# Chunked recurrent mixer layer followed by paged latent attention, prefill and decode

A Trainium2 kernel in raw Bass, and a series of changes to it. Each change is traced through the code, then its result is given.

Each engine runs its own program, and named semaphores order the engines; `then` raises a semaphore and waits for it on the same engine, while `mark` only raises it. The mixer loops over 8 head pairs: the tensor engine writes chunk products into the four banks of `bk`, and the vector engine masks them into `MM` and `Mab` in SBUF and builds the starting matrices `Tt` and `Tm`. Five levels then refine a block-triangular inverse: `level_z` forms a product in bank 0 that is masked into `Zt`, and `level_t` forms products in banks 2 and 1 that are subtracted from `Tt` and `Tm`. A scan over 8 chunks carries the state `S`, and `norm` finishes the pair, reusing the bytes of `Zt` and `Tm` as `yc` and `ysq`. After the pairs come the decode rows, the output projection and the attention over latent caches.

## The inputs

The reference program's inputs, by name, type and shape:

~~~text
x_prompt: float32 [1, 512, 1024]
x_sample: float32 [8, 1, 1024]
c_prompt: float32 [1, 1024]
c_sample: float32 [8, 1024]
state_wkv: float32 [1, 8, 16, 64, 64]
state_shift: float32 [1, 8, 1024]
cache_kv_latent: float32 [160, 128, 256]
cache_k_rope: float32 [160, 128, 64]
page_table: int32 [8, 16]
ada_w: float32 [2, 1024, 3072]
ada_b: float32 [2, 3072]
norm_pre: float32 [2, 1024]
norm_post: float32 [2, 1024]
a_mu: float32 [1, 6, 1024]
a_w_in: float32 [1, 4, 1024, 1024]
a_w0: float32 [1, 1024]
a_w1: float32 [1, 1024, 64]
a_w2: float32 [1, 64, 1024]
a_a0: float32 [1, 1024]
a_a1: float32 [1, 1024, 64]
a_a2: float32 [1, 64, 1024]
a_k_k: float32 [1, 1024]
a_k_a: float32 [1, 1024]
a_r_k: float32 [1, 16, 64]
a_gn_w: float32 [1, 1024]
a_gn_b: float32 [1, 1024]
a_w_out: float32 [1, 1024, 1024]
kv_ada_w: float32 [1024, 2048]
kv_ada_b: float32 [2048]
kv_norm: float32 [1024]
kv_w_a: float32 [1024, 320]
kv_a_norm: float32 [256]
kv_w_b: float32 [256, 8, 256]
b_w_in: float32 [1, 1024, 1408]
b_q_norm: float32 [1, 384]
b_w_q: float32 [1, 384, 8, 192]
b_w_out: float32 [1, 1024, 1024]
~~~

## The kernel

This version passes the check below. Parts that the changes do not touch are left out, as marked.

~~~python
from contextlib import ExitStack
import numpy as np
import concourse.bass as bass
from concourse import mybir
F32 = mybir.dt.float32
I32 = mybir.dt.int32
ALU = mybir.AluOpType
ACT = mybir.ActivationFunctionType
AX_X = mybir.AxisListType.X
P = 128
D = 1024
KT = D // P
T = 512
NS = 8
N = T + NS
HALF = N // 2
HD = 64
PAIRS = D // P
C = 64
NCH = T // C
TT = T // P
BLK = 2 * TT
LEVELS = (2, 4, 8, 16, 32)
NLEV = len(LEVELS)
LORA = 64
GN_EPS = 64e-5
EPS = 1e-6
H = 8
NOPE = 128
ROPE = 64
QL = 384
QT = QL // P
KVL = 256
ROPE_THETA = 10000.0
SCALE = float(NOPE + ROPE) ** -0.5
PAGE = 128
NPAGES = 16
NPHYS = 160
PAST = NPAGES * PAGE
NEG = -1e30
(V_PRE0, V_PRE1, V_POST0, V_POST1, V_MU, V_W0, V_A0, V_KK, V_KA, V_RK, V_GNW, V_GNB, V_KVN) = (
    0, 1, 2, 3, 4, 10, 11, 12, 13, 14, 15, 16, 17)
NVEC = 18
ADA_COLS = 512
ADA_GROUPS = 8 * D // ADA_COLS
ADA_MT = ADA_COLS // P
MOD_TILES = 8 * KT
M_SH0, M_SC0, M_G0, M_SH1, M_SC1, M_G1, M_SHK, M_SCK = (KT * i for i in range(8))
E05 = float(np.exp(np.float32(-0.5)))
U_R, U_K, U_V, U_G, U_W, U_A, U_SS, U_BO, U_TV, U_TB = range(10)
NUSE = 10
ARENA = 9580
def build(nc, d, o):
    ctx = ExitStack()
    with ctx:
        def sb(name, shape, dt=F32):
            return ctx.enter_context(nc.sbuf_tensor(name, shape, dt))
        def sem(name):
            return ctx.enter_context(nc.semaphore(name))
        ring = sb("ring", [P, 3, 4096])
        R0 = sb("R0", [P, KT, N])
        R1 = sb("R1", [P, KT, N])
        R2 = sb("R2", [P, KT, N])
        XM = sb("XM", [P, 4, KT, N])
        vecs = sb("vecs", [P, NVEC, KT])
        ident = sb("ident", [P, P])
        ones = sb("ones", [P, P])
        cT = sb("cT", [P, KT, 1 + NS])
        adab = sb("adab", [P, MOD_TILES])
        mod = sb("mod", [P, MOD_TILES, 1 + NS])
        A0 = sb("A0", [P, KT, 1 + NS])
        decbuf = sb("decbuf", [P, 8, PAIRS, NS])
        arena = sb("arena", [P, ARENA])
        def cutter(flat, size):
            used = [0]
            def cut(n):
                a = flat[:, used[0]:used[0] + n]
                used[0] += n
                assert used[0] <= size, (used[0], size)
                return a
            return cut
        cutA = cutter(arena, ARENA)
        cutX = cutter(ring[:, 2, :], 4096)
        cut0 = cutter(R0[:, :, :].rearrange("p a b -> p (a b)"), KT * N)
        cut2 = cutter(R2[:, :, :].rearrange("p a b -> p (a b)"), KT * N)
        maskM = cutA(256)
        lowm = cutA(C)
        lv1 = cutA(2 * C).rearrange("p (a t) -> p a t", a=2)
        lvm = cutA(NLEV * C).rearrange("p (l t) -> p l t", l=NLEV)
        id64 = cutA(C)
        bones = cutA(P)
        scanm = cutA(N)
        omka, nw0, na0 = cutA(KT), cutA(KT), cutA(KT)
        lhid = cutA(N)
        lora2 = cutA(2 * P).rearrange("p (s e) -> p s e", s=2)
        stat = arena[:, ARENA - N:ARENA]
        SAx = cutA(192)
        rhs = cutA(P)
        S = cutA(P)
        stmp = cutA(P)
        Sout = rhs
        AR = [cutA(2 * T).rearrange("p (c a t) -> p c a t", c=NCH, a=2) for _ in range(2)]
        Vx = [cutA(TT * 192).rearrange("p (c x) -> p c x", c=TT) for _ in range(2)]
        BK = [cutA(2 * T).rearrange("p (a c j) -> p a c j", a=2, c=TT) for _ in range(2)]
        pc = cutA(2 * NCH).rearrange("p (s c) -> p s c", s=2)
        MM = cutX(BLK * 256).rearrange("p (b q t) -> p b q t", b=BLK, q=4)
        Mab, Tm, Tt, Zt = (cutX(BLK * C).rearrange("p (b t) -> p b t", b=BLK) for _ in range(4))
        rT, kT, vT, bT, kmT = (cut0(N) for _ in range(5))
        wa = cut0(2 * N).rearrange("p (a n) -> p a n", a=2)
        sg, aT = wa[:, 0, :], wa[:, 1, :]
        cum, cumx = cut2(N), sg
        ecum, einv = cut0(N), cut2(N)
        kkT, sqk = cut2(N), cut2(N)
        tmb = sqk
        gT = [cut2(N) for _ in range(2)]
        bon = [cut2(N) for _ in range(2)]
        Bt, Kt_ = cutA(T), cutA(T)
        yc = Zt.rearrange("p b t -> p (b t)")
        ysq = Tm.rearrange("p b t -> p (b t)")
        lora1 = ring[:, 2, 0:KT * P].rearrange("p (k e) -> p k e", k=KT)
        shin = ring[:, 2, KT * P:KT * P + KT * NS].rearrange("p (k n) -> p k n", k=KT)
        shout = ring[:, 2, 1200:1200 + KT * (1 + NS)].rearrange("p (k n) -> p k n", k=KT)
        pj = ctx.enter_context(nc.psum_tensor("pj", [P, 2, 2, 512], F32))
        bk = ctx.enter_context(nc.psum_tensor("bk", [P, 4, 512], F32))
        pjs = [pj[:, s, :, 0:HALF] for s in range(2)]
        def two(ap):
            return ap.rearrange("p (a n) -> p a n", a=2)
        Sd = XM[:, 0, :, :].rearrange("p k n -> p (k n)")[:, 0:HD * HD].rearrange("p (i j) -> p i j", i=HD)
        Wd1 = XM[:, 1, :, :].rearrange("p k n -> p (k n)")[:, 0:HD * HD].rearrange("p (i j) -> p i j", i=HD)
        Wd2 = XM[:, 2, :, :].rearrange("p k n -> p (k n)")[:, 0:HD * HD].rearrange("p (i j) -> p i j", i=HD)
        cut0b = cutter(R2[:, :, :].rearrange("p a b -> p (a b)"), KT * N)
        dturn = cut0b(6 * P).rearrange("p (q j) -> p q j", q=6)
        dq = cut0b(6 * HD).rearrange("p (q j) -> p q j", q=6)
        sa = cut0b(HD)
        yd = cut0b(HD)
        bst, bag, rsd = cut0b(6), cut0b(2), cut0b(1)
        ydt = cut0b(P)
        Y = XM[:, 3, :, :]
        GATE = XM[:, 3, :, :]
        HN = XM[:, 1, :, :]
        HK = XM[:, 2, :, :]
        H1 = XM[:, 0, :, :]
        SQ = R2[:, :, :]
        QN = XM[:, 2, :, :]
        R2g = R2[:, :, :].rearrange("p a b -> p (a b)")
        QP = R2g[:, 0:4 * N].rearrange("p (i n) -> p i n", i=4)
        UV = R2g[:, 4 * N:4 * N + 2048].rearrange("p (a e) -> p a e", a=2)
        KN = XM[:, 1, :, :].rearrange("p k n -> p (k n)")[:, 0:H * T].rearrange("p (h t) -> p h t", h=H)
        VN = XM[:, 0, :, :].rearrange("p k n -> p (k n)")[:, 0:TT * D].rearrange("p (t e) -> p t e", t=TT)
        OG = QN
        cutB = cutter(arena, ARENA)
        kvn = cutB(5 * 384).rearrange("p (t e) -> p t e", t=5)
        ckvT = cutB(2 * N).rearrange("p (a n) -> p a n", a=2)
        kpeT = cutB(N)
        qa = cutB(QT * N).rearrange("p (a n) -> p a n", a=QT)
        cosT, sinT = cutB(N), cutB(N)
        cosN, sinN = cutB(5 * ROPE).rearrange("p (t e) -> p t e", t=5), cutB(5 * ROPE).rearrange("p (t e) -> p t e", t=5)
        kvg = cutB(KVL)
        qng = cutB(QT)
        st = cutB(N)
        kss = cutB(8)
        rtmp = cutB(N)
        qlat = cutB(2 * H * NS).rearrange("p (a h s) -> p a h s", a=2, h=H)
        A1 = cutB(KT * 9).rearrange("p (k n) -> p k n", k=KT)
        rt64 = cutB(ROPE)
        qpd = cutB(H * NS).rearrange("p (h s) -> p h s", h=H)
        olat = cutB(2 * H * NS).rearrange("p (a h s) -> p a h s", a=2, h=H)
        causal = cutB(P)
        mx, nmx, den = cutB(4), cutB(4), cutB(4)
        scb = cutB((NPAGES + 1) * H).rearrange("p (g h) -> p g h", g=NPAGES + 1)
        dmx, dmg, dsum, drc = cutB(H), cutB(H), cutB(H), cutB(H)
        PN = rtmp[:, 0:T]
        PTb = st[:, 0:T].rearrange("p (b q) -> p b q", b=TT)
        ckr = kvg
        R1g = R1[:, :, :].rearrange("p a b -> p (a b)")
        CKg = [R1g[:, 0:4096], ring[:, 0, :], ring[:, 1, :]]
        CRg = [ring[:, 2, i * 1024:(i + 1) * 1024] for i in range(3)]
        CK = [x.rearrange("p (t c) -> p t c", t=NPAGES) for x in CKg]
        CR = [x.rearrange("p (t c) -> p t c", t=NPAGES) for x in CRg]
        qag = qa.rearrange("p a n -> p (a n)")
        KC = [x.rearrange("p (a k) -> p a k", a=2) for x in (ring[:, 2, 3072:4096], qag[:, 0:1024])]
        KR = [decbuf[:, :, :, :].rearrange("p a b c -> p (a b c)")[0:ROPE], qag[0:ROPE, 1024:1536]]
        WO = [ring[:, 1, :], R1g[:, 0:4096]]
        ptab = sb("ptab", [P, NS], I32)
        pidx = sb("pidx", [P, NS], I32)
        prow = sb("prow", [P, 1])
        s_const = sem("constants_loaded")
        s_mask = sem("masks_loaded")
        s_x = sem("x_loaded")
        s_ada = [sem("ada_group_loaded0"), sem("ada_group_loaded1")]
        s_ada_mm = sem("ada_products_done")
        s_ada_out = sem("ada_tiles_stored")
        s_sq = sem("squares_ready")
        s_ss = sem("square_sums_done")
        s_ms = sem("mean_squares_ready")
        s_rstd = sem("rstd_ready")
        s_xm = sem("mixed_input_ready")
        s_l1 = sem("lora1_loaded")
        s_hid = sem("lora_hidden_products")
        s_hida = sem("lora_hidden_by_act")
        s_hidr = sem("lora_hidden_ready")
        s_shout = sem("shift_rows_ready")
        s_store = sem("outputs_stored")
        s_dve, s_act, s_pool = sem("dve_steps"), sem("act_steps"), sem("pool_steps")
        s_pw = [sem("pair_weights_loaded0"), sem("pair_weights_loaded1")]
        s_pjm = sem("projection_slot_filled")
        s_ra = sem("projection_slot_read_by_act")
        s_rd = sem("projection_slot_read_by_dve")
        s_pa = sem("pair_factors_by_act")
        s_pd = sem("pair_factors_by_dve")
        s_pp = sem("pair_factors_by_pool")
        s_M = sem("chunk_products_done")
        s_Me = sem("chunk_products_masked")
        s_Z = sem("inverse_z_product")
        s_Ze = sem("inverse_z_stored")
        s_T = sem("inverse_t_product")
        s_Te = sem("inverse_t_stored")
        s_sc = sem("scan_products")
        s_sce = sem("scan_operand_stored")
        s_Se = sem("state_updated")
        s_gna = sem("group_norm_by_act")
        s_gnd = sem("group_norm_centered")
        s_gnp = sem("group_norm_sums")
        s_yT = sem("mixer_tile_ready")
        s_So = sem("state_transposed")
        s_Soa = sem("state_out_ready")
        s_Sst = sem("state_out_stored")
        s_zero = sem("padding_cleared")
        s_zp = sem("pair_vectors_ready")
        s_xr = sem("x_loaded_again")
        s_w = [sem(f"weights_loaded{i}") for i in range(3)]
        s_wu = sem("weights_used")
        s_adb = sem("later_ada_tiles_stored")
        s_dt = sem("decode_factors_turned")
        s_dta = sem("decode_factors_stored")
# ... lines 236 to 295 left out
        SI = {key: n for n, key in enumerate(stream)}
        NST = len(stream)
        B_Q, B_PE, B_K, B_V, B_L = 11, 19, 27, 35, 43
        NSTEP = TT * H
        def scored(n):
            return 5 * (n // TT) + n % TT + 1
        def used(n):
            name, g = stream[n]
            if name == "ada":
                return s_wu, n + 1
            return {"w_out": (s_om, 4 * g + 4), "kv_w_a": (s_kvm, 5), "b_w_in": (s_bm, QT + 4 * g),
                    "w_q": (s_bm, B_K if g else B_PE), "uk": (s_bm, B_L + 1)}[name]
# ... lines 308 to 310 left out
            def mark(ins, s=None):
                s = own if s is None else s
                count[id(s)] = count.get(id(s), 0) + 1
                ins.then_inc(s, 1)
                return s, count[id(s)]
            def then(ins, s=None):
                eng.wait_ge(*mark(ins, s))
            return then, mark
        def store_state(sp, m):
            sp.wait_ge(s_Soa, m + 1)
            for h in range(2):
                sp.dma_start(o["wkv_p"][2 * m + h], Sout[h * HD:(h + 1) * HD, h * HD:(h + 1) * HD]).then_inc(s_Sst, 16)
        @block.sync
        def _(sp):
            for name, dst in (("ident", ident[:, :]), ("ones", ones[:, :]), ("vecs", vecs[:, :, :]),
                              ("adab", adab[:, :]), ("cT", cT[:, :, :])):
                sp.dma_start(dst, d[name]).then_inc(s_const, 16)
            sp.dma_start(R0[:, :, :], d["xT"]).then_inc(s_x, 16)
            for g in range(6):
                if g >= 2:
                    sp.wait_ge(s_ada_mm, g - 1)
                sp.dma_start(ring[:, g % 2, :], d["ada"][g]).then_inc(s_ada[g % 2], 16)
            for m in range(PAIRS):
                if m < 2:
                    sp.wait_ge(s_ada_mm, 5 + m)
# ... lines 336 to 339 left out
                if m >= 2:
                    store_state(sp, m - 2)
            store_state(sp, PAIRS - 2)
            store_state(sp, PAIRS - 1)
            sp.wait_ge(s_yT, PAIRS)
            sp.wait_ge(s_pp, 3 * PAIRS)
            sp.wait_ge(s_pa, 4 * PAIRS)
            sp.dma_start(R0[:, :, :], d["xT"]).then_inc(s_xr, 16)
            sp.dma_start(Sd, d["Sd"]).then_inc(s_sd, 16)
# ... lines 349 to 363 left out
            sp.wait_ge(s_y, 16)
            sp.wait_ge(s_Sst, 32 * PAIRS)
            sp.wait_ge(s_store, 16)
            sp.wait_ge(s_dso, 16)
            sp.wait_ge(s_kvo, 160)
        @block.scalar
        def _(act):
            then, mark = counter(act, s_act)
            A = nc.scalar.activation
            nc.scalar.preload_act_table_set("natural_log_exp_and_others")
            for name, dst in (("scanm", scanm), ("maskM", maskM), ("lowm", lowm), ("lv1", lv1), ("lvm", lvm),
                              ("id64", id64), ("bones", bones)):
                act.dma_start(dst, d[name]).then_inc(s_mask, 16)
            act.dma_start(lora1, d["lora1"]).then_inc(s_l1, 16)
            act.dma_start(shin, d["shiftT"]).then_inc(s_l1, 16)
# ... lines 379 to 439 left out
            def scan(m, ch):
                pr = slice((ch % 2) * C, (ch % 2) * C + C)
                n = 4 * (NCH * m + ch)
                act.wait_ge(s_sc, n + 1)
                if ch == 0 and m >= 1:
                    act.wait_ge(s_Sst, 32 * m)
                mark(A(rhs[pr], bk[pr, 3, 0:P], ACT.Copy, scale=-1.0), s_sce)
                act.wait_ge(s_sc, n + 2)
                mark(A(SAx[pr].rearrange("p (h x) -> p h x", x=HD)[:, 0:3:2, :],
                       bk[pr, 0, 0:P].rearrange("p (h x) -> p h x", h=2), ACT.Identity), s_sce)
# ... lines 450 to 459 left out
            for part in ("r", "k", "v", "g", "wa", "kk", "cum", "tv", "tb"):
                prep(0, part)
            for m in range(PAIRS):
                more = m + 1 < PAIRS
                if more:
                    for part in ("r", "k", "v", "g", "wa"):
# ... lines 466 to 475 left out
                if more:
                    prep(m + 1, "tb")
            act.wait_ge(s_yT, PAIRS)
            act.wait_ge(s_pp, 3 * PAIRS)
            act.wait_ge(s_Sst, 32 * PAIRS)
            for name, dst in (("cosT", cosT), ("sinT", sinT), ("cosN", cosN), ("sinN", sinN), ("kvg", kvg),
                              ("qng", qng), ("causal", causal), ("prow", prow[:, :])):
                act.dma_start(dst, d[name]).then_inc(s_cb, 16)
            act.dma_start(ptab[:, :], d["page_table"]).then_inc(s_pt, 16)
            def ada(n):
                g = stream[n][1]
                act.wait_ge(s_wu, n + 1)
                for t in range(ADA_MT):
                    mark(A(mod[:, ADA_MT * g + t, :], bk[:, n % 2, 9 * t:9 * t + 9], ACT.Identity,
                           bias=adab[:, ADA_MT * g + t:ADA_MT * g + t + 1]), s_adb)
            def turn_factors():
                act.wait_ge(s_dt, 1)
                mark(A(dturn[0:HD, 0:4, :], pj[0:HD, 0, 0, :].rearrange("p (q j) -> p q j", q=4), ACT.Identity))
                then(A(dturn[0:HD, 4:6, :], pj[0:HD, 0, 1, 0:256].rearrange("p (q j) -> p q j", q=2), ACT.Identity))
                for hp in range(2):
                    act.dma_start(dq[hp * HD:(hp + 1) * HD], dturn[0:HD, :, hp * HD:(hp + 1) * HD]).then_inc(s_dq, 16)
# ... lines 497 to 509 left out
            def out_tiles(layer):
                for t in range(KT):
                    act.wait_ge(s_om, KT * layer + t + 1)
                    mark(A(two(SQ[:, t, :]), pjs[t % 2], ACT.Square), s_nq)
                    mark(A(two(Y[:, t, :]), pjs[t % 2], ACT.Identity), s_oa)
            nn = [0]
            def rstd(x):
                nn[0] += 1
                act.wait_ge(s_nd, nn[0])
                then(A(x, x, ACT.Ln))
                mark(A(x, x, ACT.Exp, scale=-0.5), s_na)
# ... lines 521 to 570 left out
            def row_exp(n):
                w = (n % TT + 1) * P
                act.wait_ge(s_sd1, n + 1)
                act.wait_ge(s_pt1, n)
                mark(A(PN[:, 0:w], bk[:, 0, 0:w], ACT.Exp, scale=SCALE, bias=nmx[:, 0:1], accum_out=den[:, 0:1]), s_sa1)
            def rows_turned(n):
                w = (n % TT + 1) * P
                act.wait_ge(s_pt1, n + 1)
                act.wait_ge(s_po, n)
                mark(A(PTb[:, 0:n % TT + 1, :], bk[:, 1, 0:w].rearrange("p (b q) -> p b q", q=P), ACT.Identity), s_pa1)
            def cache_turned(n):
                act.wait_ge(s_kt, n + 1)
                if n >= 2:
                    act.wait_ge(s_ds, scored(n - 2))
                mark(A(KC[n % 2], pj[:, 0, :, :], ACT.Identity), s_kta)
            def decode_exp(s):
                act.wait_ge(s_dsd, 3 * s + 2)
                mark(A(scb, scb, ACT.Exp, scale=SCALE), s_dsa)
# ... lines 589 to 601 left out
        def _(pe):
# ... lines 603 to 674 left out
            def turn_v(m):
                pe.wait_ge(s_rd, 3 * m + 2)
                for t in range(TT):
                    last = tr(pj[:, 0, 0, t * P:(t + 1) * P], vT[:, t * P:(t + 1) * P], ident[:, :])
                last.then_inc(s_pjm, 1)
            def turn_bk(m):
                pe.wait_ge(s_pd, 4 * m + 4)
                pe.wait_ge(s_rd, 3 * m + 3)
                for a, x in ((0, cum), (1, sqk)):
                    for t in range(TT):
                        last = tr(pj[:, 1, a, t * P:(t + 1) * P], x[:, t * P:(t + 1) * P], ident[:, :])
                last.then_inc(s_pjm, 1)
            def chunk_products(m):
                v = m % 2
                pe.wait_ge(s_pd, 4 * m + 4)
                if m >= 1:
                    pe.wait_ge(s_yT, m)
                    pe.wait_ge(s_Soa, m)
                for half in range(2):
                    for h in range(2):
                        r = slice(h * HD, (h + 1) * HD)
                        for u in range(4):
                            t, cp = 2 * half + u // 2, u % 2
                            ch = 2 * t + cp
                            for a, x in ((0, Bt), (1, Kt_)):
                                c0 = (u // 2) * 256 + a * P
                                last = mm(bk[cp * C:(cp + 1) * C, 2 * half + h, c0:c0 + P], x[r, ch * C:(ch + 1) * C],
                                          AR[v][r, ch, :, :].rearrange("p a t -> p (a t)"), start=True, stop=True)
                        last.then_inc(s_M, 1)
                pe.wait_ge(s_Me, 5 * m + 2)
                for h in range(2):
                    r = slice(h * HD, (h + 1) * HD)
                    for ch in range(NCH):
                        t, cp = ch // 2, ch % 2
                        last = mm(bk[cp * C:(cp + 1) * C, h, t * C:(t + 1) * C], AR[v][r, ch, 0, :],
                                  Bt[r, ch * C:(ch + 1) * C], start=True, stop=True)
                last.then_inc(s_M, 1)
            def blocks(out, lhsT, rhs_):
                for b in range(BLK):
                    for cp in range(2):
                        r = slice(cp * C, (cp + 1) * C)
                        last = mm(bk[r, out, b * C:(b + 1) * C], lhsT[r, b, :], rhs_[r, b, :], start=True, stop=True)
                return last
            def level_z(m, l):
                pe.wait_ge(s_Te, (NLEV + 1) * m + l + 1)
                blocks(0, Mab, Tt).then_inc(s_Z, 1)
            def level_t(m, l):
                pe.wait_ge(s_Ze, NLEV * m + l + 1)
                blocks(2, Tm, Zt).then_inc(s_T, 1)
                if l < NLEV - 1:
                    blocks(1, Zt, Tm).then_inc(s_T, 1)
            def scan(m, ch):
                v = m % 2
                t, cp = ch // 2, ch % 2
                pr = slice(cp * C, (cp + 1) * C)
                n = NCH * m + ch
                both = lambda x: x.rearrange("p (h x) -> p h x", x=HD)[:, 0:3:2, :]
                pe.wait_ge(s_Se, n + m + 1)
                if ch == 0:
                    pe.wait_ge(s_Te, (NLEV + 1) * (m + 1))
                mm(bk[pr, 3, 0:P], AR[v][:, ch, 0, :], S, start=True, stop=False)
                for h in range(2):
                    last = mm(bk[pr, 3, h * HD:(h + 1) * HD], MM[pr, h * TT + t, 2, :],
                              Vx[v][pr, t, h * P:h * P + HD], start=False, stop=(h == 1))
                last.then_inc(s_sc, 1)
                pe.wait_ge(s_sce, 2 * n + 1)
                for h in range(2):
                    last = mm(bk[pr, 0, h * HD:(h + 1) * HD], Tt[pr, h * TT + t, :], rhs[pr, h * HD:(h + 1) * HD],
                              start=True, stop=True)
                last.then_inc(s_sc, 1)
                pe.wait_ge(s_sce, 2 * n + 2)
                mm(bk[:, 1, 0:P], BK[v][pr, 0, t, :], both(SAx[pr]), start=True, stop=False)
                mm(bk[:, 1, 0:P], BK[v][pr, 1, t, :], both(Vx[v][pr, t, :]), start=False, stop=True).then_inc(s_sc, 1)
                y = bk[:, 2, ch * C:(ch + 1) * C]
                mm(y, S, AR[v][:, ch, 1, :], start=True, stop=False)
                for h in range(2):
                    mm(y, SAx[pr, h * HD:h * HD + P], MM[pr, h * TT + t, 1, :], start=False, stop=False)
                    last = mm(y, Vx[v][pr, t, h * HD:h * HD + P], MM[pr, h * TT + t, 3, :],
                              start=False, stop=(h == 1))
                last.then_inc(s_sc, 1)
            def norm(m):
                pe.wait_ge(s_gna, 3 * m + 1)
                mm(bk[:, 0, :], bones, yc, start=True, stop=True).then_inc(s_gnp, 1)
                pe.wait_ge(s_Se, (NCH + 1) * (m + 1))
                tr(bk[:, 3, 0:P], S, ident[:, :]).then_inc(s_So, 1)
                pe.wait_ge(s_gna, 3 * m + 2)
                mm(bk[:, 1, :], bones, ysq, start=True, stop=True).then_inc(s_gnp, 1)
            pe.wait_ge(s_mask, 112)
            for e in range(4):
                project(0, e)
            lora(0, 0)
            lora(0, 1)
            head_sums(0, 0)
            head_sums(0, 1)
            turn_v(0)
            turn_bk(0)
            for m in range(PAIRS):
                more = m + 1 < PAIRS
                chunk_products(m)
                if more:
                    project(m + 1, 0)
                for l in range(NLEV):
                    level_z(m, l)
                    if more:
# ... lines 779 to 794 left out
            def arrived(n):
                pe.wait_ge(s_w[n % 3], 16 * (n // 3 + 1))
            pe.wait_ge(s_yT, PAIRS)
            pe.wait_ge(s_Soa, PAIRS)
            pe.wait_ge(s_pp, 3 * PAIRS)
            for q in range(6):
                last = tr(pj[0:HD, 0, q // 4, (q % 4) * P:(q % 4 + 1) * P], decbuf[:, q, :, :].rearrange("p m s -> p (m s)"),
# ... lines 802 to 816 left out
            def sums(src, k, last):
                for a in range(2):
                    i = mm(bk[:, 2 + a, 0:HALF], ones[:, :], src[:, k, a * HALF:(a + 1) * HALF], start=(k == 0), stop=last)
                return i
# ... lines 821 to 856 left out
            def kv_turn(t):
                c = P if t < TT else NS
                pe.wait_ge(s_kvn, t + 1)
                pe.wait_ge(s_kvs, t)
                pe.wait_ge(s_nd, 2)
                for a in range(3):
                    last = tr(bk[:, 2, a * c:(a + 1) * c], kvn[0:c, t, a * P:(a + 1) * P], ident[0:c, 0:c])
                last.then_inc(s_kvt, 1)
# ... lines 865 to 942 left out
            def scores(n):
                h, q = n // TT, n % TT
                r = slice((h % 2) * ROPE, (h % 2 + 1) * ROPE)
                w = (q + 1) * P
                qs = slice(q * P, (q + 1) * P)
                pe.wait_ge(s_sa1, n)
                mm(bk[:, 0, 0:w], QN[:, h, qs], KN[:, h, 0:w], start=True, stop=False)
                mm(bk[:, 0, 0:w], QP[r, h // 2, qs], kpeT[r, 0:w], start=False, stop=True).then_inc(s_sm, 1)
            def turn_rows(n):
                pe.wait_ge(s_sd2, n + 1)
                pe.wait_ge(s_pa1, n)
                for b in range(n % TT + 1):
                    last = tr(bk[:, 1, b * P:(b + 1) * P], PN[:, b * P:(b + 1) * P], ident[:, :])
                last.then_inc(s_pt1, 1)
            def row_values(n):
                h, q = n // TT, n % TT
                pe.wait_ge(s_pa1, n + 1)
                if q == 0:
                    pe.wait_ge(s_pog, h)
                for b in range(q + 1):
                    last = mm(bk[:, 2, q * P:(q + 1) * P], VN[:, b, h * P:(h + 1) * P], PTb[:, b, :], start=(b == 0), stop=(b == q))
                last.then_inc(s_po, 1)
# ... lines 965 to 1032 left out
        def _(pool):
            then, mark = counter(pool, s_pool)
            G = nc.gpsimd
# ... lines 1036 to 1041 left out
            then(G.memset(Vx[1][:, :, HD:2 * HD], 0.0), s_zero)
            for m in range(PAIRS):
                v = m % 2
                col = lambda n: vecs[:, n, m:m + 1]
# ... lines 1046 to 1067 left out
            def reduce_max(s_):
                pool.wait_ge(s_dsd, 3 * s_ + 1)
                mark(G.partition_all_reduce(dmg, dmx, P, bass.bass_isa.ReduceOp.max), s_dsp)
            pool.wait_ge(s_pidx, 1)
            pool.wait_ge(s_bm, B_L + 1)
            def gather(s_):
                off = bass.IndirectOffsetOnAxis(ap=pidx[:, s_:s_ + 1], axis=0)
                G.indirect_dma_start(CKg[s_ % 3], None, d["cache_c"], off).then_inc(s_ck[s_ % 3], 16)
                G.indirect_dma_start(CRg[s_ % 3], None, d["cache_r"], off).then_inc(s_ck[s_ % 3], 16)
# ... lines 1077 to 1084 left out
        def _(dve):
            then, mark = counter(dve, s_dve)
            V = nc.vector
            dve.wait_ge(s_const, 80)
            def ada(g):
                dve.wait_ge(s_ada_mm, g + 1)
                mark(V.tensor_tensor(mod[:, ADA_MT * g:ADA_MT * (g + 1), :],
                                     bk[:, g % 2, 0:36].rearrange("p (t n) -> p t n", n=9),
                                     adab[:, ADA_MT * g:ADA_MT * (g + 1)].unsqueeze(2).to_broadcast([P, ADA_MT, 9]),
                                     ALU.add), s_ada_out)
# ... lines 1095 to 1112 left out
            then(V.tensor_copy(shout, R1[:, :, T - 1:N]), s_shout)
            mark(V.tensor_tensor(R2[:, :, 1:T], R1[:, :, 0:T - 1], R1[:, :, 1:T], ALU.subtract))
            mark(V.tensor_scalar(R2[:, :, 0:1], R1[:, :, 0:1], -1.0, None, ALU.mult))
            dve.wait_ge(s_l1, 32)
            then(V.tensor_tensor(R2[:, :, T:N], shin, R1[:, :, T:N], ALU.subtract))
            for n, (e, dst) in enumerate(((4, 0), (5, 1), (2, 2), (3, 3), (0, 0), (1, 1))):
                if n >= 4:
                    dve.wait_ge(s_hid, n - 3)
                for k in range(KT):
                    last = V.scalar_tensor_tensor(XM[:, dst, k, :], R2[:, k, :], vecs[:, V_MU + e, k:k + 1],
                                                  R1[:, k, :], ALU.mult, ALU.add)
                    if k < KT - 1:
# ... lines 1125 to 1128 left out
            def chunk(x, t0=0):
                return x[:, 0:T].rearrange("p (c t) -> p c t", c=NCH)
            def prep(m, part):
# ... lines 1132 to 1139 left out
                if part == "cum":
                    dve.wait_ge(s_pa, 4 * m + 2)
                    dve.wait_ge(s_mask, 112)
                    then(V.tensor_tensor_scan(cum, scanm, sg, 0.0, ALU.mult, ALU.add))
                    then(V.tensor_tensor(cumx, cum, sg, ALU.subtract), s_pd)
                if part == "ss":
                    dve.wait_ge(s_pjm, NUSE * m + U_SS + 1)
                    then(V.tensor_scalar(two(sqk), pjs[0], 1e-24, None, ALU.max), s_rd)
                if part == "kk":
                    dve.wait_ge(s_pa, 4 * m + 3)
                    then(V.scalar_tensor_tensor(kkT, kT, col(V_KK), sqk, ALU.mult, ALU.mult), s_pd)
                if part == "rk":
                    dve.wait_ge(s_pp, 3 * m + 1)
                    then(V.scalar_tensor_tensor(tmb, rT, col(V_RK), kmT, ALU.mult, ALU.mult), s_pd)
                if part == "bon":
                    dve.wait_ge(s_pjm, NUSE * m + U_BO + 1)
                    then(V.tensor_tensor(two(bon[v]), pjs[1], two(vT), ALU.mult), s_rd)
                if part == "ar":
                    dve.wait_ge(s_pa, 4 * m + 4)
                    then(V.tensor_tensor(AR[v][:, :, 0, :], chunk(kkT), chunk(cumx), ALU.mult))
                    then(V.tensor_tensor(AR[v][:, :, 1, :], chunk(rT), chunk(ecum), ALU.mult))
                    then(V.tensor_copy(pc[:, v, :], ecum[:, C - 1:T:C]))
                if part == "bt":
                    dve.wait_ge(s_pp, 3 * m + 2)
                    then(V.tensor_tensor(Bt, bT[:, 0:T], einv[:, 0:T], ALU.mult))
                    then(V.tensor_tensor(Kt_, kmT[:, 0:T], einv[:, 0:T], ALU.mult))
                if part == "bh":
                    pcb = pc[:, v, :].unsqueeze(2).to_broadcast([P, NCH, C])
                    then(V.tensor_tensor(chunk(cum), chunk(Bt), pcb, ALU.mult))
                    then(V.tensor_tensor(chunk(sqk), chunk(Kt_), pcb, ALU.mult), s_pd)
            def masks(m):
                if m == 0:
                    dve.wait_ge(s_store, 16)
                for n in range(4):
                    half, h = n // 2, n % 2
                    dve.wait_ge(s_M, 5 * m + n + 1)
                    b0 = h * TT + 2 * half
                    then(V.tensor_tensor(MM[:, b0:b0 + 2, :, :].rearrange("p b q t -> p b (q t)"),
                                         bk[:, n, :].rearrange("p (b x) -> p b x", b=2),
                                         maskM.unsqueeze(1).to_broadcast([P, 2, 256]), ALU.mult), s_Me)
                dve.wait_ge(s_M, 5 * m + 5)
                then(V.tensor_tensor(Mab.rearrange("p (h b) t -> p h b t", h=2),
                                     bk[:, 0:2, 0:256].rearrange("p h (b t) -> p h b t", b=TT),
                                     lowm.unsqueeze(1).unsqueeze(1).to_broadcast([P, 2, TT, C]), ALU.mult), s_Me)
                idb = id64.unsqueeze(1).to_broadcast([P, BLK, C])
                for x, dst, a in ((MM[:, :, 0, :], Tt, 1), (Mab, Tm, 0)):
                    then(V.scalar_tensor_tensor(dst, x, -1.0, lv1[:, a, :].unsqueeze(1).to_broadcast([P, BLK, C]),
                                                ALU.mult, ALU.mult))
                    then(V.tensor_tensor(dst, dst, idb, ALU.add), s_Te if a else None)
            def level_z(m, l):
                dve.wait_ge(s_Z, NLEV * m + l + 1)
                then(V.tensor_tensor(Zt, bk[:, 0, :].rearrange("p (b t) -> p b t", b=BLK),
                                     lvm[:, l, :].unsqueeze(1).to_broadcast([P, BLK, C]), ALU.mult), s_Ze)
            def level_t(m, l):
                n = (2 * NLEV - 1) * m + 2 * l
                dve.wait_ge(s_T, n + 1)
                mark(V.tensor_tensor(Tt, Tt, bk[:, 2, :].rearrange("p (b t) -> p b t", b=BLK), ALU.subtract), s_Te)
                if l < NLEV - 1:
                    dve.wait_ge(s_T, n + 2)
                    mark(V.tensor_tensor(Tm, Tm, bk[:, 1, :].rearrange("p (b t) -> p b t", b=BLK), ALU.subtract))
            def scan(m, ch):
                v = m % 2
                n = 4 * (NCH * m + ch)
                dve.wait_ge(s_sc, n + 3)
                then(V.tensor_tensor(stmp, bk[:, 1, 0:P], bones, ALU.mult))
                dve.wait_ge(s_sc, n + 4)
                then(V.scalar_tensor_tensor(S, S, pc[:, v, ch:ch + 1], stmp, ALU.mult, ALU.add), s_Se)
            def norm(m):
                v = m % 2
                dve.wait_ge(s_gnp, 2 * m + 1)
                then(V.scalar_tensor_tensor(yc, bk[:, 0, :], -1.0 / HD, yc, ALU.mult, ALU.add), s_gnd)
                dve.wait_ge(s_gna, 3 * m + 3)
                then(V.tensor_tensor(yc, yc, ysq, ALU.mult))
                then(V.tensor_scalar(yc, yc, vecs[:, V_GNW, m:m + 1], vecs[:, V_GNB, m:m + 1], ALU.mult, ALU.add))
                then(V.tensor_tensor(yc, yc, bon[v][:, 0:T], ALU.add))
                then(V.tensor_tensor(R1[:, m, 0:T], yc, gT[v][:, 0:T], ALU.mult), s_yT)
            for part in ("g", "cum", "ss", "kk", "rk", "bon", "ar", "bt", "bh"):
                prep(0, part)
            for m in range(PAIRS):
                more = m + 1 < PAIRS
                if m >= 1:
                    dve.wait_ge(s_So, m)
                then(V.memset(S, 0.0), s_Se)
                masks(m)
                for l in range(NLEV):
                    level_z(m, l)
                    if more and l == 3:
                        prep(m + 1, "g")
                    level_t(m, l)
                if more:
                    prep(m + 1, "cum")
                for ch in range(NCH):
                    scan(m, ch)
                    if more and 1 <= ch <= 7:
                        prep(m + 1, (None, "ss", "kk", "rk", "bon", "ar", None, "bt")[ch])
                if more:
                    prep(m + 1, "bh")
                norm(m)
            bi = lambda q: dq[:, q, :].unsqueeze(1).to_broadcast([P, HD, HD])
            bj = lambda x: x.unsqueeze(2).to_broadcast([P, HD, HD])
            dve.wait_ge(s_pt, 16)
            dve.wait_ge(s_cb, 128)
            then(V.tensor_scalar(pidx[:, :], ptab[:, :], 8.0, prow[:, 0:1], ALU.mult, ALU.add), s_pidx)
            dve.wait_ge(s_dq, 32)
# ... lines 1244 to 1247 left out
            dve.wait_ge(s_dp, 1)
            then(V.tensor_tensor(Wd2, Wd2, Wd1, ALU.subtract), s_dd)
            dve.wait_ge(s_dp, 2)
            then(V.tensor_tensor(Sd, Sd, Wd2, ALU.add), s_dd)
# ... lines 1252 to 1255 left out
            dve.wait_ge(s_dr, 1)
            then(V.tensor_scalar(yd, yd, bag[:, 0:1], rsd, ALU.subtract, ALU.mult), s_dd)
            dve.wait_ge(s_ydt, 1)
            r1d = R1[:, :, T:N]
            bc = lambda x: x.unsqueeze(2).to_broadcast([P, KT, NS])
            then(V.tensor_tensor(r1d, pj[:, 1, 0, 0:HD].rearrange("p (m s) -> p m s", m=PAIRS), bc(vecs[:, V_GNW, :]), ALU.mult))
            then(V.tensor_tensor(r1d, r1d, bc(vecs[:, V_GNB, :]), ALU.add))
            then(V.tensor_tensor(r1d, r1d, decbuf[:, 6, :, :], ALU.add))
            then(V.tensor_tensor(r1d, r1d, decbuf[:, 7, :, :], ALU.mult), s_r1)
            nn = [0]
            def mean(width):
                nn[0] += 1
                dve.wait_ge(s_ns, nn[0])
                then(V.tensor_scalar(two(st), bk[:, 2:4, 0:HALF], 1.0 / width, EPS, ALU.mult, ALU.add), s_nd)
                return nn[0]
# ... lines 1271 to 1335 left out
            def gate_head(h):
                dve.wait_ge(s_po, TT * (h + 1))
                then(V.tensor_tensor(OG[:, h, 0:T], bk[:, 2, :], GATE[:, h, 0:T], ALU.mult), s_pog)
            def cache_turned(n):
                dve.wait_ge(s_kt, n + 1)
                if n >= 2:
                    dve.wait_ge(s_ds, scored(n - 2))
                mark(V.tensor_copy(KR[n % 2], pj[0:ROPE, 1, 0, :]), s_ktd)
            def decode_max(s):
                dve.wait_ge(s_ds, 5 * s + 5)
                dve.wait_ge(s_dv, s)
                mark(V.tensor_copy(scb[:, 0:NPAGES, :], pj[:, 1, 1, 0:NPAGES * H].rearrange("p (g h) -> p g h", g=NPAGES)))
                then(V.memset(scb[:, NPAGES, :], NEG))
                then(V.tensor_copy(scb[0:1, NPAGES, :], pj[0:1, 1, 1, NPAGES * H:(NPAGES + 1) * H]))
                then(V.tensor_reduce(dmx, scb.rearrange("p g h -> p h g"), AX_X, ALU.max), s_dsd)
            def decode_sum(s):
                dve.wait_ge(s_dsp, s + 1)
                then(V.tensor_tensor(scb, scb, dmg.unsqueeze(1).to_broadcast([P, NPAGES + 1, H]), ALU.subtract), s_dsd)
                dve.wait_ge(s_dsa, s + 1)
                then(V.tensor_reduce(dsum, scb.rearrange("p g h -> p h g"), AX_X, ALU.add), s_dsd)
            def decode_latent(s):
                dve.wait_ge(s_dn, s + 1)
                dve.wait_ge(s_dv, s + 1)
                then(V.reciprocal(drc, bk[:, 3, 0:H]))
                then(V.tensor_tensor(olat[:, :, :, s], bk[:, 3, 2 * H:4 * H].rearrange("p (a h) -> p a h", a=2),
                                     drc.unsqueeze(1).to_broadcast([P, 2, H]), ALU.mult), s_dvd)
# ... lines 1362 to 1383 left out
def host_layout(i):
    f = np.float32
    def feat(a):
        a = np.asarray(a)
        lead = a.shape[:-1]
        a = a.reshape(*lead, KT, P)
        return np.moveaxis(a, -1, 0)
    def cols(a, width):
        k, n = a.shape
        return np.ascontiguousarray(a.reshape(k // P, P, n // width, width).transpose(2, 1, 0, 3))
# ... lines 1394 to 1406 left out
    w = i["a_w_in"][0]
    r["w_in"] = np.ascontiguousarray(w.reshape(4, KT, P, PAIRS, P).transpose(3, 2, 0, 1, 4)).reshape(PAIRS, P, 4096)
    l1 = np.concatenate([i["a_w1"][0], i["a_a1"][0]], 1)
    r["lora1"] = np.ascontiguousarray(l1.reshape(KT, P, P).transpose(1, 0, 2))
    l2 = np.concatenate([i["a_w2"][0], i["a_a2"][0]], 0)
    r["lora2"] = np.ascontiguousarray(l2.reshape(P, PAIRS, P).transpose(1, 0, 2))
    st = i["state_wkv"][0].reshape(NS, PAIRS, 2, HD, HD).transpose(2, 1, 0, 3, 4)
    r["Sd"] = np.ascontiguousarray(st.reshape(P, HD, HD))
    r["w_out"] = cols(i["a_w_out"][0], 512).reshape(2, P, 4096)
# ... lines 1416 to 1460 left out
OUTS = {"shift": (P, KT, 1 + NS), "wkv_p": (2 * PAIRS, HD, HD), "wkv_s": (P, HD, HD), "ckv": (N, KVL),
        "kpe": (N, ROPE), "y": (P, KT, N)}
def kernel(**inputs):
# ... lines 1464 to 1467 left out
    d = {k: nc.dram_tensor(f"in_{k}", a.shape, mybir.dt.from_np(a.dtype), kind="ExternalInput").ap()
         for k, a in arrays.items()}
    o = {k: nc.dram_tensor(f"out_{k}", s, F32, kind="ExternalOutput").ap() for k, s in OUTS.items()}
# ... lines 1471 to 1473 left out
    y = np.asarray(r["out_y"]).transpose(2, 1, 0).reshape(N, D)
    wkv_s = np.asarray(r["out_wkv_s"]).reshape(2, PAIRS, NS, HD, HD).transpose(2, 1, 0, 3, 4).reshape(1, NS, 2 * PAIRS, HD, HD)
    ckv, kpe = np.asarray(r["out_ckv"]), np.asarray(r["out_kpe"])
    return (y[None, 0:T], y[T:, None], np.asarray(r["out_wkv_p"])[None, None], sh[0][None, None],
            ckv[None, 0:T], kpe[None, 0:T], wkv_s, sh[1:][None], ckv[T:, None], kpe[T:, None])
~~~

## The check

Each version is built for the chip and then run in the instruction-level simulator with its race detector on. The run must end, and the outputs must be finite and agree with the reference within bounds. A version can fail by a data race (a PSUM bank conflict among them), a semaphore race, a deadlock, NaN or inf, wrong values, a read of memory that it has not written, or a refusal by the build. The simulator fills memory that was never written with NaN and refuses most reads of bytes that still belong to an earlier tile.

## Change 1, to the kernel above

~~~diff
--- before.py
+++ after.py
@@ -720,9 +720,10 @@
                 blocks(0, Mab, Tt).then_inc(s_Z, 1)
             def level_t(m, l):
                 pe.wait_ge(s_Ze, NLEV * m + l + 1)
-                blocks(2, Tm, Zt).then_inc(s_T, 1)
+                last = blocks(2, Tm, Zt)
                 if l < NLEV - 1:
-                    blocks(1, Zt, Tm).then_inc(s_T, 1)
+                    last = blocks(1, Zt, Tm)
+                last.then_inc(s_T, 1)
             def scan(m, ch):
                 v = m % 2
                 t, cp = ch // 2, ch % 2
@@ -1182,7 +1183,7 @@
                                      bk[:, 0:2, 0:256].rearrange("p h (b t) -> p h b t", b=TT),
                                      lowm.unsqueeze(1).unsqueeze(1).to_broadcast([P, 2, TT, C]), ALU.mult), s_Me)
                 idb = id64.unsqueeze(1).to_broadcast([P, BLK, C])
-                for x, dst, a in ((MM[:, :, 0, :], Tt, 1), (Mab, Tm, 0)):
+                for x, dst, a in ((Mab, Tm, 0), (MM[:, :, 0, :], Tt, 1)):
                     then(V.scalar_tensor_tensor(dst, x, -1.0, lv1[:, a, :].unsqueeze(1).to_broadcast([P, BLK, C]),
                                                 ALU.mult, ALU.mult))
                     then(V.tensor_tensor(dst, dst, idb, ALU.add), s_Te if a else None)
@@ -1191,12 +1192,10 @@
                 then(V.tensor_tensor(Zt, bk[:, 0, :].rearrange("p (b t) -> p b t", b=BLK),
                                      lvm[:, l, :].unsqueeze(1).to_broadcast([P, BLK, C]), ALU.mult), s_Ze)
             def level_t(m, l):
-                n = (2 * NLEV - 1) * m + 2 * l
-                dve.wait_ge(s_T, n + 1)
-                mark(V.tensor_tensor(Tt, Tt, bk[:, 2, :].rearrange("p (b t) -> p b t", b=BLK), ALU.subtract), s_Te)
+                dve.wait_ge(s_T, NLEV * m + l + 1)
                 if l < NLEV - 1:
-                    dve.wait_ge(s_T, n + 2)
-                    mark(V.tensor_tensor(Tm, Tm, bk[:, 1, :].rearrange("p (b t) -> p b t", b=BLK), ALU.subtract))
+                    then(V.tensor_tensor(Tm, Tm, bk[:, 1, :].rearrange("p (b t) -> p b t", b=BLK), ALU.subtract))
+                then(V.tensor_tensor(Tt, Tt, bk[:, 2, :].rearrange("p (b t) -> p b t", b=BLK), ALU.subtract), s_Te)
             def scan(m, ch):
                 v = m % 2
                 n = 4 * (NCH * m + ch)
~~~

The change makes the tensor engine's `level_t` signal `s_T` once per level, after its last product, and makes the vector engine update `Tm` before `Tt` in both `masks` and `level_t`. Two things are to be checked: whether every `s_T` wait matches one increment per level across all pairs, and whether each `s_Te` increment comes only after both `Tt` and `Tm` are ready for their readers.

On the tensor engine `level_t` issues `blocks(2, Tm, Zt)` and, below the last level, `blocks(1, Zt, Tm)`; `last.then_inc(s_T, 1)` hangs on the final product issued. That is 5 increments per pair. The vector engine waits for `NLEV * m + l + 1`, so 5m + 1 to 5m + 5, the running count at each level. The Trainium skill's page "TensorE: Matmul & The Clock Gate" states that matmuls complete in program order, so one increment covers both banks and both reads of `Tm`.

In `masks` the entry `(Mab, Tm, 0)` comes first with both instructions in `then`, and only the `a` = 1 pass raises `s_Te`. In `level_t` the `Tm` write is also in `then`, ahead of the `Tt` write that raises `s_Te`. One plus five increments per pair match `(NLEV + 1) * m + l + 1` and the scan's `(NLEV + 1) * (m + 1)`, and each follows a finished `Tm`. Banks 1 and 2 are refilled only after a later `s_Ze`, or after the pair's sixth `s_Te`, so both vector reads are over.

Verdict: it passes the check.

Result: the version passed the check.

## Change 2, to the kernel above

~~~diff
--- before.py
+++ after.py
@@ -1182,7 +1182,7 @@
                                      bk[:, 0:2, 0:256].rearrange("p h (b t) -> p h b t", b=TT),
                                      lowm.unsqueeze(1).unsqueeze(1).to_broadcast([P, 2, TT, C]), ALU.mult), s_Me)
                 idb = id64.unsqueeze(1).to_broadcast([P, BLK, C])
-                for x, dst, a in ((MM[:, :, 0, :], Tt, 1), (Mab, Tm, 0)):
+                for x, dst, a in ((Mab, Tm, 0), (MM[:, :, 0, :], Tt, 1)):
                     then(V.scalar_tensor_tensor(dst, x, -1.0, lv1[:, a, :].unsqueeze(1).to_broadcast([P, BLK, C]),
                                                 ALU.mult, ALU.mult))
                     then(V.tensor_tensor(dst, dst, idb, ALU.add), s_Te if a else None)
~~~

The change swaps the order in which `masks` builds its two starting matrices, so that `Tm` is formed from `Mab` before `Tt` is formed from `MM`. Two things are to be checked: whether `s_Te` is still raised once per pair by the write that finishes `Tt`, and whether all earlier readers of the bytes under `Tm`, including those through `ysq`, are done when `masks` writes it.

In `masks` only the pass with `a` = 1 hands `s_Te` to `then`; the pass with `a` = 0 raises `s_dve`. The tuple holds one of each, so `s_Te` is raised once, by the `ALU.add` that finishes `Tt`. With five from `level_t` that is 6 per pair, and the tensor engine's first `level_z` waits for 6m + 1.

`cutX` puts `Tm`, and so `ysq`, at columns 2560 to 3071 of `ring[:, 2, :]`; `lora1`, `shin` and `shout` end by column 1272. The vector engine's `norm(m - 1)` reads `ysq` in `then`, after it has waited for the third of that pair's `s_gna` signals from the scalar engine. The tensor engine passes `pe.wait_ge(s_yT, m)` in `chunk_products(m)` only after that `norm`, which itself needs `s_gnp` from the tensor engine's `norm(m - 1)`; both products of the latter therefore stand earlier in its program. By the in-order matmul completion in the Trainium skill's page "TensorE: Matmul & The Clock Gate", `dve.wait_ge(s_M, 5 * m + 5)`, ahead of both passes, covers the `ysq` product and the previous pair's reads of `Tm`.

Verdict: it passes the check.

Result: the version passed the check.

## Change 3, on top of change 1

~~~diff
--- before.py
+++ after.py
@@ -1183,7 +1183,7 @@
                                      bk[:, 0:2, 0:256].rearrange("p h (b t) -> p h b t", b=TT),
                                      lowm.unsqueeze(1).unsqueeze(1).to_broadcast([P, 2, TT, C]), ALU.mult), s_Me)
                 idb = id64.unsqueeze(1).to_broadcast([P, BLK, C])
-                for x, dst, a in ((Mab, Tm, 0), (MM[:, :, 0, :], Tt, 1)):
+                for x, dst, a in ((MM[:, :, 0, :], Tt, 1), (Mab, Tm, 0)):
                     then(V.scalar_tensor_tensor(dst, x, -1.0, lv1[:, a, :].unsqueeze(1).to_broadcast([P, BLK, C]),
                                                 ALU.mult, ALU.mult))
                     then(V.tensor_tensor(dst, dst, idb, ALU.add), s_Te if a else None)
~~~

The change reverses the loop order in `masks`, so that `Tt` is built and signalled on `s_Te` before `Tm` is built from `Mab`. Two things are to be checked: whether the tensor engine's first read of `Tm` in `level_t` is ordered after the write in `masks` by `s_Ze`, and whether `level_z`, once released by `s_Te`, touches only buffers that the building of `Tm` leaves unwritten.

In `masks` the `Tt` pass runs first, and its `ALU.add` raises `s_Te` to 6m + 1. The `Tm` pass follows with both instructions in `then`, so the vector engine waits for the finished `Tm` before it leaves `masks`. Only afterwards does it enter `level_z`, whose write of `Zt` raises `s_Ze` to 5m + 1. The tensor engine's `level_t(m, 0)` waits for that value before `blocks(2, Tm, Zt)`, its first read of `Tm`, so the read follows the build.

Released at 6m + 1, the tensor engine's `level_z` issues `blocks(0, Mab, Tt)`: it reads `Mab` and `Tt` and writes bank 0. The `Tm` pass reads `Mab`, `lv1` and `id64` and writes columns 2560 to 3071 of `ring[:, 2, :]`; `Mab` lies at 2048 to 2559 and `Tt` at 3072 to 3583. In that window both engines only read `Mab`. The pass uses no PSUM, and the earlier read of `bk[:, 0:2, 0:256]` sits in `then` ahead of `s_Te`, so bank 0 is free as well.

Verdict: it passes the check.

Result: the version passed the check.

## Change 4, on top of change 2

~~~diff
--- before.py
+++ after.py
@@ -720,9 +720,10 @@
                 blocks(0, Mab, Tt).then_inc(s_Z, 1)
             def level_t(m, l):
                 pe.wait_ge(s_Ze, NLEV * m + l + 1)
-                blocks(2, Tm, Zt).then_inc(s_T, 1)
+                last = blocks(2, Tm, Zt)
                 if l < NLEV - 1:
-                    blocks(1, Zt, Tm).then_inc(s_T, 1)
+                    last = blocks(1, Zt, Tm)
+                last.then_inc(s_T, 1)
             def scan(m, ch):
                 v = m % 2
                 t, cp = ch // 2, ch % 2
~~~

The change makes the tensor engine's `level_t` raise `s_T` once per level, on its last product, instead of once per product. Two things are to be checked: whether the single increment covers the products in both bank 2 and bank 1 before the vector engine reads them, and whether the counts awaited by the vector engine's `level_t` equal the increments that `s_T` receives.

For levels 0 to 3 `last.then_inc(s_T, 1)` sits on the final product of `blocks(1, Zt, Tm)`, issued after `blocks(2, Tm, Zt)`. The Trainium skill's page "TensorE: Matmul & The Clock Gate" states that matmuls complete in program order, so when `s_T` reaches 1 both banks are filled, and the vector engine's first wait is safe.

The tensor engine raises `s_T` 5 times per pair. The vector engine still takes `n = (2 * NLEV - 1) * m + 2 * l` and waits for `n + 1` and, below level 4, `n + 2`: 9 steps per pair. In pair 0 at level 0 it passes 1, updates `Tt`, raises `s_Te` to 2, and stops at `dve.wait_ge(s_T, n + 2)`, which asks for 2 while `s_T` is 1.

The second `s_T` belongs to the tensor engine's `level_t(0, 1)`, behind its wait for `s_Ze` at 2. `s_Ze` is 1, and its second increment is the `Zt` write in the vector engine's `level_z(0, 1)`, behind the blocked wait. Each engine waits for the other, and the first pair deadlocks.

Verdict: it deadlocks.

Result: the version deadlocked.

~~~text
DeadlockException: Deadlock detected!
simulate(): machine quiescent with 54 timeline(s) still parked — deadlock:
  core 0 I-2008: parked on DeviceAcquire { device: Engine { engine: PE, component: WAIT_STAGE }, role: OTHER, parts: DeviceParts { mask: 65535, mode: 0 } }
  core 0 I-2008: parked on SemWait { wait: SyncWait { sync_type: semaphore, id: 132, ant_name: Some("inverse_z_stored"), wait_mode: sem_ge_imm, wait_value: Some(2), wait_reg: None }, receive_overhead_ns: 29 }
  core 0 I-2009: parked on DeviceAcquire { device: Engine { engine: PE, component: WAIT_STAGE }, role: OTHER, parts: DeviceParts { mask: 65535, mode: 0 } }
  core 0 I-2010: parked on DeviceAcquire { device: Engine { engine: PE, component: WAIT_STAGE }, role: OTHER, parts: DeviceParts { mask: 65535, mode: 0 } }
[cut]
~~~
